# A change to a kernel

A Trainium2 kernel in Tile. Each change is traced through the code before it is run; then its result is given, and at the end why.

## The inputs

From the reference program:

~~~python
D_MODEL = 1024
BATCH = 1
SEQ = 512
DEPTH = 2
N_MIXERS = 2
CONV_CHANNELS = D_MODEL
CONV_WIDTH = 31
HEAD_DIM = 64
HEADS_PER_GROUP = 4
DILATION_PAIRS = ((128, 1), (512, 4), (2048, 16))
N_GROUPS = len(DILATION_PAIRS)
N_HEADS = N_GROUPS * HEADS_PER_GROUP
D_ATTN = N_HEADS * HEAD_DIM
N_BUCKETS = 32
REL_MAX_DISTANCE = 2048
D_FF = -(-8 * D_MODEL // (3 * 256)) * 256
EPS = 1e-6
N_CONV_LAYERS = (DEPTH + 1) // 2
N_ATTN_LAYERS = DEPTH // 2
NEG_INF = -1e30
DEPTH_2 = 1
RET_HEADS = 8
DSA_HEADS = 8
RET_WIDTH = RET_HEADS * HEAD_DIM
DSA_WIDTH = DSA_HEADS * HEAD_DIM
MIX_WIDTH = RET_WIDTH + DSA_WIDTH
IDX_HEADS = 8
IDX_DIM = 64
TOPK_MAX = 256
RET_CHUNK = 128
Q_BLOCK = 128
D_FF_2 = 2816
CONV_WIDTH_2 = 3
ROPE_THETA = 10000.0
IN_SIZES = (RET_WIDTH, RET_WIDTH, RET_WIDTH, RET_WIDTH,
            DSA_WIDTH, HEAD_DIM, HEAD_DIM,
            IDX_HEADS * IDX_DIM, IDX_DIM, IDX_HEADS)
_drawn_inputs = setup_inputs
def setup_inputs(seed=0):
    out = dict(first_inputs(seed))
    for name, value in second_inputs(seed + 1).items():
        if name != "x":
            out[name + "_2"] = value
    return out
def setup_inputs(seed=0):
    import zlib
    import numpy as np
    out = dict(_drawn_inputs(seed))
    spreads = {}
    factors = {'conv_b_pw1': 2.685,
     'conv_ln_b': 3.103,
     'mix_norm_post_2': 3.507,
     'ffn_norm_pre_2': 3.483,
     'ffn_norm_post_2': 5.084,
     'conv_b_2': 7.058}
    for name, (base, spread) in spreads.items():
        noise = np.random.default_rng([zlib.crc32(name.encode()), seed]).standard_normal(out[name].shape)
        drawn = base * np.exp(spread * noise) if base else spread * noise
        out[name] = __import__('jax').numpy.asarray(drawn.astype(out[name].dtype))
    for name, factor in factors.items():
        out[name] = (out[name] * factor).astype(out[name].dtype)
    return out
~~~

## The kernel

This version passes the check below. Parts that the changes do not touch are left out, as marked.

~~~python
import math
import numpy as np
import concourse.bass as bass
import concourse.tile as tile
from concourse import mybir
F32 = mybir.dt.float32
F32R = mybir.dt.float32r
AF = mybir.ActivationFunctionType
ALU = mybir.AluOpType
AX = mybir.AxisListType
PSUM = bass.MemoryType.PSUM
P = 128
T = 512
D = 1024
KD = D // P
FF = 2816
MF = FF // P
HALF = MF // 2
EPS = 1e-6
NEG = -1e30
CW = 31
HD = 64
DIL = ((128, 1), (512, 4), (2048, 16))
NRET = 8
ACC = ALU.add
MUL = ALU.mult
SUB = ALU.subtract
UW = CW - 1 + T + 1
PE_GROUPS = [0, 0, 0, 4, 8, 8, 8, 8]
VEC = {}
def _layout():
    o = 0
    for n, w in (("nm0", 8), ("nf0", 8), ("nm1", 8), ("nf1", 8), ("fin", 8), ("bpw1", 16), ("wdw", 8 * CW), ("wdq", 8 * 32), ("bdw", 8),
                 ("lng", 8), ("lnb", 8), ("bpw2", 8), ("pre2", 8), ("post2", 8), ("fpre2", 8), ("fpost2", 8),
                 ("cw", 3 * 2 * MF), ("cb", 2 * MF)):
        VEC[n] = (o, w)
        o += w
    return o
NV = _layout()
def t5_bucket(dist):
    n = np.maximum(dist, 0)
    nf = np.maximum(n, 1).astype(np.float32)
    large = 16 + (np.log(nf / np.float32(16)) / np.float32(math.log(2048 / 16)) * np.float32(16)).astype(np.int32)
    return np.where(n < 16, n, np.minimum(large, 31))
def const_arrays():
    c = {}
    c["ident"] = np.eye(P, dtype=np.float32)
    c["quad"] = np.ascontiguousarray(np.tile(np.eye(32, dtype=np.float32), (4, 1)))
    c["anti"] = np.ascontiguousarray(np.eye(P, dtype=np.float32)[::-1])
    oh = np.zeros((32, 3, 384), np.float32)
    inv = np.full((4, 3, 384), 8 * NEG, np.float32)
    e = np.arange(383)
    dist = 255 - e
    for g, (w, d) in enumerate(DIL):
        step = 4 if g == 2 else 1
        ok = (dist >= 0) & (dist <= (128 if g == 0 else 127)) & (dist % step == 0)
        b = t5_bucket(dist * d // step)
        for i in np.nonzero(ok)[0]:
            oh[b[i], g, i] = 1.0
            inv[:, g, i] = 0.0
    c["onehot"] = oh
    c["inval"] = inv
    return c
def block2_consts():
    c = {}
    inv = 10000.0 ** (-np.arange(0, HD, 2, dtype=np.float32) / HD)
    ang = np.arange(T, dtype=np.float32)[:, None] * inv[None, :].astype(np.float32)
    cos, sin = np.cos(ang).T.astype(np.float32), np.sin(ang).T.astype(np.float32)
    c["ropeC"] = np.ascontiguousarray(np.tile(cos, (4, 1)))
    c["ropeS"] = np.ascontiguousarray(np.concatenate([-sin, sin, -sin, sin], 0))
    lg = np.log(1.0 - 2.0 ** (-5.0 - np.arange(NRET, dtype=np.float64)))
    pos = np.arange(P)
    diff = pos[None, :] - pos[:, None]
    dec = np.where(diff >= 0, np.exp(lg[:, None, None] * np.maximum(diff, 0)), 0.0) * HD ** -0.5
    order = [0, 2, 4, 6, 1, 3, 5, 7]
    c["decT"] = np.ascontiguousarray(dec[order].transpose(1, 0, 2)).astype(np.float32)
    head = np.arange(P) // HD
    c["bdiag"] = (head[:, None] == head[None, :]).astype(np.float32)
    xi = np.exp(lg[:, None] * (pos + 1.0)[None, :])
    c["xi"] = np.stack([xi[2 * k + head] for k in range(4)], 1).astype(np.float32)
    c["zeta"] = np.ascontiguousarray((np.exp(lg[:, None] * (P - 1.0 - pos)[None, :]) * HD ** -0.5).T).astype(np.float32)
    gc = np.exp(lg * P)
    c["gamC"] = np.stack([gc[2 * k + head] for k in range(4)], 1).astype(np.float32)
    i = np.arange(P)
    c["causal"] = np.where(i[None, :] <= i[:, None], 0.0, 8 * NEG).astype(np.float32)
    return c
def _units_m(w, pad=None):
    k, n = w.shape
    return np.ascontiguousarray(w.reshape(k // P, P, n // P, P).transpose(2, 1, 0, 3)).reshape(n // P, P, k)
def _units_pair(a, b):
    ua, ub = _units_m(a), _units_m(b)
    return np.ascontiguousarray(np.stack([ua, ub], 1)).reshape(-1, P, a.shape[0])
def _units_down(w):
    k, n = w.shape
    blk = w.reshape(2, HALF, P, 2, 512).transpose(0, 3, 1, 2, 4).reshape(2, 2 * HALF // 2, 2, P, 512)
    return np.ascontiguousarray(blk.transpose(0, 1, 3, 2, 4)).reshape(2, HALF, P, 1024)
def _cols(v):
    return np.ascontiguousarray(v.reshape(-1, P).T)
def prep(inp):
    f = lambda n: np.asarray(inp[n])
    a = {}
    a["xT"] = np.ascontiguousarray(f("x")[0].T).reshape(KD, P, T)
    w = f("conv_w_pw1")[0]
    a["w_pw1"] = _units_pair(w[:, :D], w[:, D:])
    a["w_pw2"] = _units_m(f("conv_w_pw2")[0])
    for l in range(2):
        a[f"w_gu{l}"] = _units_pair(f("ffn_w_gate")[l], f("ffn_w_up")[l])
        a[f"w_dn{l}"] = _units_down(f("ffn_w_down")[l])
    w = f("attn_w_qkv")[0]
    qc, kc, vc = w[:, :768], w[:, 768:1536], w[:, 1536:]
    qk = np.concatenate([x[:, g * 256:(g + 1) * 256] for g in range(3) for x in (qc, kc)], 1)
    a["w_qk"] = _units_m(qk)
    v = vc.reshape(2, 4, P, 3, 256).transpose(3, 0, 2, 1, 4)
    a["w_v"] = np.ascontiguousarray(v).reshape(6, P, 1024)
# ... lines 115 to 119 left out
    a["w_f2"] = _units_m(np.concatenate([ik, ak, iq] + qk + [rg, aq], 1))
    a["w_ia"] = np.ascontiguousarray(np.concatenate([iw, av], 1).reshape(KD, P, 72).transpose(1, 0, 2)).reshape(1, P, 576)
    a["w_rv"] = np.ascontiguousarray(rv.reshape(4, 2, P, 512).transpose(0, 2, 1, 3)).reshape(4, P, 1024)
    a["w_out2"] = _units_m(f("w_out_2")[0])
# ... lines 124 to 127 left out
    def put(n, x):
        o, wd = VEC[n]
        vec[:, o:o + wd] = x
# ... lines 131 to 135 left out
    put("bpw1", _cols(f("conv_b_pw1")[0]))
    put("wdw", f("conv_w_dw")[0].reshape(CW, KD, P).transpose(2, 1, 0).reshape(P, -1))
    w = np.concatenate([f("conv_w_dw")[0], np.zeros((1, D), np.float32)], 0)
    put("wdq", w.reshape(8, 4, KD, 4, 32).transpose(1, 4, 2, 3, 0).reshape(P, -1))
    put("bdw", _cols(f("conv_b_dw")[0]))
    put("lng", _cols(f("conv_ln_g")[0]))
    put("lnb", _cols(f("conv_ln_b")[0]))
# ... lines 143 to 153 left out
class Kern:
    def __init__(self, tc, A, O, stop=None):
        self.tc, self.nc, self.A, self.O, self.stop = tc, tc.nc, A, O, stop
        self.NR, self.NH = 3, 5
    def weight_order(self):
        A = self.A
        u = []
        def all_of(n, lo=0, hi=None):
            for i in range(lo, A[n].shape[0] if hi is None else hi):
                u.append(A[n][i])
        all_of("w_pw1")
        all_of("w_pw2")
        def ffn(l):
            for h in range(2):
                all_of(f"w_gu{l}", h * 2 * HALF, (h + 1) * 2 * HALF)
                for i in range(HALF):
                    u.append(A[f"w_dn{l}"][h, i])
        ffn(0)
        all_of("w_qk", 0, 8)
# ... lines 173 to 185 left out
    def start_stream(self):
        self.units = self.weight_order()
        self.upos = 0
        self.ready = []
    def _prep_unit(self):
        if self.upos >= len(self.units):
            return
        src = self.units[self.upos]
# ... lines 194 to 196 left out
        raw = self.wp.tile([P, 1024], F32, tag="raw", name="raw", bufs=self.NR)
        nc.sync.dma_start(raw[:, :n], src)
        h = self.wp.tile([P, 1024], F32R, tag="wh", name="wh", bufs=self.NH)
        nc.scalar.activation(h[:, :n], raw[:, :n], AF.Copy)
        lo = self.wp.tile([P, 1024], F32R, tag="wl", name="wl", bufs=self.NH)
        nc.vector.tensor_tensor(lo[:, :n], raw[:, :n], h.bitcast(F32)[:, :n], op=SUB)
        self.ready.append((h, lo))
    def unit(self):
        self._prep_unit()
        return self.ready.pop(0)
    def v(self, name, i):
        o = VEC[name][0] + i
        return self.vec[:, o:o + 1]
    def tmp(self, name="t", dt=F32, bufs=None, cols=T):
        return self.tp.tile([P, cols], dt, tag=name, name=name, **({} if bufs is None else {"bufs": bufs}))
    def psb(self, shape=None, name="mm"):
        return self.pp.tile(shape or [P, T], F32, tag="mm", name=name, bufs=6)
    def aux(self, shape=None, name="aux"):
        return self.pp.tile(shape or [P, T], F32, tag="aux", name=name, bufs=2)
    def mm3(self, ps, lh, ll, rh, rl, start, stop):
        nc = self.nc
        nc.tensor.matmul(ps, lh, rh, start=start, stop=False)
        nc.tensor.matmul(ps, lh, rl, start=False, stop=False)
        nc.tensor.matmul(ps, ll, rh, start=False, stop=stop)
    def split(self, src, h, l):
        self.nc.scalar.activation(h, src, AF.Copy)
        self.nc.vector.tensor_tensor(l, src, h.bitcast(F32), op=SUB)
    def prod_m(self, nm, rh, rl, evac, first=4, K=KD):
        i = 0
        while i < nm:
            g = first if i == 0 else 1
            ws = [self.unit() for _ in range(g)]
            ps = [self.psb() for _ in range(g)]
            for k in range(K):
                for j in range(g):
                    s = slice(k * P, (k + 1) * P)
                    self.mm3(ps[j], ws[j][0][:, s], ws[j][1][:, s], rh[k], rl[k], k == 0, k == K - 1)
            for j in range(g):
                evac(i + j, ps[j])
            i += g
    def sq_start(self):
        self.sqacc = [None, None]
    def sq_add(self, src, which=0):
        nc = self.nc
        acc = self.sqacc[which]
        s = self.tmp("sq", bufs=2) if acc is not None else self.tmp("sqacc", bufs=2)
        nc.scalar.activation(s, src, AF.Square)
        if acc is None:
            self.sqacc[which] = s
        else:
            nc.gpsimd.tensor_tensor(acc, acc, s, op=ACC)
    def colsum(self, acc, ps):
        for b in range(4):
            self.nc.tensor.matmul(ps[:, b:b + 1], acc[:, b * P:(b + 1) * P], self.ones[:, 0:1], start=True, stop=True)
    def rstd_of(self, ps, n=4, dim=D):
        nc = self.nc
        m = self.sp.tile([P, n], F32, tag="ms", name="ms", bufs=2)
        nc.vector.tensor_scalar(m, ps, 1.0 / dim, EPS, op0=MUL, op1=ACC)
        r = self.sp.tile([P, n], F32, tag="rs", name="rs", bufs=4)
        nc.gpsimd.tensor_tensor(r, m, self.mhalf[:, 0:1].to_broadcast([P, n]), op=ALU.pow)
        return r
    def tok_bcast(self, r, out=None):
        nc = self.nc
        ps = self.aux()
        for b in range(4):
            nc.tensor.matmul(ps[:, b * P:(b + 1) * P], r[:, b:b + 1].to_broadcast([P, P]), self.ident, start=True,
                             stop=True)
        if out is None:
            out = self.tmp("rstdB", bufs=2)
        nc.scalar.activation(out, ps, AF.Copy)
        return out
    def rms_finish(self):
        ps = self.aux()
        self.colsum(self.sqacc[0], ps)
        r = self.rstd_of(ps[:, 0:4])
        return r, self.tok_bcast(r)
    def feed(self, c, gname):
        nc = self.nc
        g = self.v(gname, c)
        h = self.ap.tile([P, T], F32R, tag="xh", name="xh")
        l = self.ap.tile([P, T], F32R, tag="xl", name="xl")
        nc.scalar.activation(h, self.x[c], AF.Copy, scale=g)
        nc.vector.scalar_tensor_tensor(l, self.x[c], g, h.bitcast(F32), op0=MUL, op1=SUB)
        self.xh[c], self.xl[c] = h, l
        self.sq_add(self.x[c])
    def ffn_tail(self, gate, up, mids):
        nc = self.nc
        mid = self.tmp("t")
        nc.vector.tensor_tensor(mid, gate, up, op=MUL)
        h = self.mp.tile([P, T], F32R, tag="mh", name="mh")
        l = self.mp.tile([P, T], F32R, tag="ml", name="ml")
        self.split(mid, h, l)
        mids.append((h, l))
    def ffn(self, chunk_fn, last_fn, first):
        nc = self.nc
        for half in range(2):
            mids = self.mids = []
            self.half = half
            self.prod_m(2 * HALF, self.xh, self.xl, chunk_fn, first=first if half == 0 else 1)
            cur = None
            nb = 0
            for grp in range(2):
                ps = [self.psb() for _ in range(4)]
                for k in range(HALF):
                    if nb % 2 == 0:
                        cur = self.unit()
                    o = (nb % 2) * 512
                    nb += 1
                    for j in range(4):
                        s = slice(o + j * P, o + (j + 1) * P)
                        self.mm3(ps[j], cur[0][:, s], cur[1][:, s], mids[k][0], mids[k][1], k == 0, k == HALF - 1)
                for j in range(4):
                    last_fn(grp * 4 + j, ps[j], half)
    def ffn1_chunk(self, i, ps):
        nc = self.nc
        t = self.tmp("t")
        nc.vector.tensor_tensor(t, ps, self.rB, op=MUL)
        if i % 2 == 0:
            s = self.tmp("sg", bufs=2)
            nc.scalar.activation(s, t, AF.Silu)
            self.gate = s
        else:
            self.ffn_tail(self.gate, t, self.mids)
    def ffn_last(self, after):
        def f(c, ps, half):
            self.nc.vector.tensor_tensor(self.x[c], ps, self.x[c], op=ACC)
            if half == 1:
                after(c)
        return f
    def conv_layer(self):
        nc = self.nc
        tc = self.tc
        with tc.tile_pool(name="conv", bufs=1) as cp:
            a_t, us, self.U, self.W = {}, {}, {}, {}
            def pw1(i, ps):
                c = i // 2
                t = self.tmp("t")
                if i == 0:
                    self.r0, self.rB = self.rms_finish()
                nc.vector.tensor_tensor(t, ps, self.rB, op=MUL)
                if i % 2 == 0:
                    a_t[c] = t
                    return
                s = self.tmp("sg", bufs=2)
                nc.scalar.activation(s, t, AF.Sigmoid, bias=self.v("bpw1", 8 + c))
                u = cp.tile([P, UW], F32, tag="u", name="u", bufs=6)
                nc.vector.memset(u[:, :CW - 1], 0.0)
                nc.vector.memset(u[:, UW - 1:], 0.0)
                nc.vector.scalar_tensor_tensor(u[:, CW - 1:UW - 1], a_t[c], self.v("bpw1", c), s, op0=ACC, op1=MUL)
                us[c] = u
                if PE_GROUPS[c]:
                    self.shifts(c, u, cp)
            self.prod_m(16, self.xh, self.xl, pw1, first=2)
            vs = {}
            self.lsq = []
            for c in range(KD):
                self.dw(c, us[c], cp, vs)
            self.ln(vs, cp)
            def pw2(c, ps):
                nc.vector.scalar_tensor_tensor(self.x[c], ps, self.v("bpw2", c), self.x[c], op0=ACC, op1=ACC)
                self.feed(c, "nf0")
            self.sq_start()
            yh, yl = self.yh, self.yl
            self.prod_m(8, yh, yl, pw2, first=4)
    def shifts(self, c, u, cp):
        nc = self.nc
        scr = self.dp.tile([P, UW], F32, name=f"uscr{c}")
        nc.sync.dma_start(scr, u)
        U = cp.tile([P, 4, UW - 3], F32, tag="U", name="U", bufs=3)
        for s in range(4):
            src = scr[:, s:s + UW - 3].rearrange("(r c) i -> c r i", r=4)
            nc.sync.dma_start(U[32 * s:32 * s + 32], src)
        W = cp.tile([P, 32, 32], F32, tag="W", name="W", bufs=2)
        o = VEC["wdq"][0] + 32 * c
        nc.gpsimd.tensor_tensor(W, self.quad[:, None, :].to_broadcast([P, 32, 32]),
                                self.vec[:, o:o + 32, None].to_broadcast([P, 32, 32]), op=MUL)
        self.U[c], self.W[c] = U, W
    def wtap(self, c, j):
        o = VEC["wdw"][0] + c * CW + j
        return self.vec[:, o:o + 1]
    def dw(self, c, u, cp, vs):
        nc = self.nc
        ng = PE_GROUPS[c]
        vt = cp.tile([P, T], F32, tag=f"v{c}", name=f"v{c}")
        ps = None
        if ng:
            ps = self.psb()
            U, W = self.U[c], self.W[c]
            for g in range(ng):
                for r in range(4):
                    nc.tensor.matmul(ps[32 * r:32 * r + 32, :], W[:, 8 * r + g], U[:, r, 4 * g:4 * g + T], start=g == 0,
                                     stop=g == ng - 1)
        j = 4 * ng
        if j < CW:
            nc.vector.tensor_scalar(vt, u[:, j:j + T], self.wtap(c, j), self.v("bdw", c), op0=MUL, op1=ACC)
            j += 1
            while j < CW:
                nc.vector.scalar_tensor_tensor(vt, u[:, j:j + T], self.wtap(c, j), vt, op0=MUL, op1=ACC)
                j += 1
            if ps is not None:
                nc.vector.tensor_tensor(vt, ps, vt, op=ACC)
        if c == 0:
            pm = self.aux()
            nc.tensor.matmul(pm, self.onesP, vt, start=True, stop=True)
            self.sh = cp.tile([P, T], F32, tag="shift", name="shift")
            nc.scalar.activation(self.sh, pm, AF.Copy, scale=1.0 / P)
        if ng * 4 >= CW:
            nc.vector.scalar_tensor_tensor(vt, ps, self.v("bdw", c), self.sh, op0=ACC, op1=SUB)
        else:
            nc.vector.tensor_tensor(vt, vt, self.sh, op=SUB)
        vs[c] = vt
        q = self.tmp("sq", bufs=2)
        if c == 0:
            q = cp.tile([P, T], F32, tag="qacc", name="qacc")
        nc.scalar.activation(q, vt, AF.Square)
        if c == 0:
            self.qacc = q
            self.vacc = cp.tile([P, T], F32, tag="vacc", name="vacc")
            nc.scalar.activation(self.vacc, vt, AF.Copy)
        elif c < 6:
            nc.gpsimd.tensor_tensor(self.vacc, self.vacc, vt, op=ACC)
            nc.gpsimd.tensor_tensor(self.qacc, self.qacc, q, op=ACC)
        else:
            self.lsq.append((vt, q))
    def ln(self, vs, cp):
        nc = self.nc
        ps = self.aux()
        parts = [(self.vacc, self.qacc)] + self.lsq
        for i in range(2):
            for b in range(4):
                for n, pair in enumerate(parts):
                    nc.tensor.matmul(ps[:, 4 * i + b:4 * i + b + 1], pair[i][:, b * P:(b + 1) * P], self.ones[:, 0:1],
                                     start=n == 0, stop=n == len(parts) - 1)
        st = self.sp.tile([P, 8], F32, tag="lnst", name="lnst")
        nc.vector.tensor_scalar(st, ps[:, 0:8], 1.0 / D, None, op0=MUL)
        m2 = self.sp.tile([P, 4], F32, tag="lnm2", name="lnm2")
        nc.vector.tensor_tensor(m2, st[:, 0:4], st[:, 0:4], op=MUL)
        var = self.sp.tile([P, 4], F32, tag="lnvar", name="lnvar")
        nc.vector.scalar_tensor_tensor(var, st[:, 4:8], EPS, m2, op0=ACC, op1=SUB)
        r = self.sp.tile([P, 4], F32, tag="rs", name="rs", bufs=4)
        nc.gpsimd.tensor_tensor(r, var, self.mhalf[:, 0:1].to_broadcast([P, 4]), op=ALU.pow)
        muB = self.tok_bcast(st[:, 0:4], cp.tile([P, T], F32, name="muB"))
        rB = self.tok_bcast(r, cp.tile([P, T], F32, name="rB2"))
        warm = self.sp.tile([P, 1], F32, name="warm")
        nc.scalar.activation(warm, self.ones, AF.Silu)
        self.yh, self.yl = {}, {}
        for c in range(KD):
            t = self.tmp("t")
            nc.vector.tensor_tensor(t, vs[c], muB, op=SUB)
            nc.vector.tensor_tensor(t, t, rB, op=MUL)
            s = self.tmp("sg", bufs=2)
            nc.scalar.activation(s, t, AF.Silu, scale=self.v("lng", c), bias=self.v("lnb", c))
            h = self.ap.tile([P, T], F32R, tag="xh", name="yh")
            l = self.ap.tile([P, T], F32R, tag="xl", name="yl")
            self.split(s, h, l)
            self.yh[c], self.yl[c] = h, l
    def attn_bias(self, bp):
        nc, A = self.nc, self.A
        rel = bp.tile([32, 12], F32, name="rel")
        nc.scalar.dma_start(rel, A["rel"])
        oh = bp.tile([32, 3, 384], F32, name="onehot")
        nc.scalar.dma_start(oh, A["onehot"])
        inv = bp.tile([4, 3, 384], F32, name="inval")
        nc.scalar.dma_start(inv, A["inval"])
        self.fr = self.dp.tile([12, 384], F32, name="fr")
        for g in range(3):
            ps = self.aux([P, T])
            nc.tensor.matmul(ps[0:4, 0:384], rel[:, g * 4:(g + 1) * 4], oh[:, g], start=True, stop=True)
            f = bp.tile([4, 384], F32, tag="frow", name="frow", bufs=2)
            nc.vector.scalar_tensor_tensor(f, ps[0:4, 0:384], 8.0, inv[:, g], op0=MUL, op1=ACC)
            nc.scalar.dma_start(self.fr[g * 4:(g + 1) * 4, :], f)
    def bias_tiles(self, bp):
        nc, A = self.nc, self.A
        anti = bp.tile([P, P], F32, name="anti")
        nc.gpsimd.dma_start(anti, A["anti"])
        self.bias = []
        for g in range(3):
            lo = 0 if g == 0 else 128
            n = 256 - lo
            bt = bp.tile([P, 4, n], F32, name=f"bias{g}")
            for h in range(4):
                hk = self.tmp("t")
                row = self.fr[g * 4 + h]
                src = bass.AP(row.tensor, row.offset + lo, [[1, P], [1, n]])
                nc.gpsimd.dma_start(hk[:, :n], src)
                ps = self.aux()
                nc.tensor.matmul(ps[:, :n], anti, hk[:, :n], start=True, stop=True)
                nc.vector.tensor_copy(bt[:, h], ps[:, :n])
            self.bias.append(bt)
    def tok_view(self, ap, g):
        return ap.rearrange("(b p) c -> p b c", p=P) if g == 0 else ap.rearrange("(p b) c -> p b c", b=4)
    def perm(self, ap):
        return ap.rearrange("p (i r) -> p r i", r=4)
    def qk_evac(self, g, kind, pair, ps):
        nc = self.nc
        if g == 0:
            nat = self.tmp("t")
            nc.vector.tensor_tensor(nat, ps, self.rB, op=MUL)
        else:
            nat = self.tmp("t")
            nc.vector.tensor_tensor(nat.rearrange("p (r i) -> p r i", r=4), self.perm(ps), self.perm(self.rB), op=MUL)
        bp = self.bp
        out = []
        if kind == 0:
            for hh in range(2):
                a, b = (slice(0, 64), slice(64, 128)) if hh == 0 else (slice(64, 128), slice(0, 64))
                q = bp.tile([P, T], F32R, tag="qs", name="qs", bufs=5)
                nc.scalar.activation(q[a], nat[a], AF.Copy)
                nc.vector.tensor_tensor(q[b], nat[a], q[a].bitcast(F32), op=SUB)
                out.append(q)
            self.qs[g, pair] = out
        else:
            kl = bp.tile([P, T], F32R, tag="kl", name="kl", bufs=2)
            for hh in range(2):
                a, b = (slice(0, 64), slice(64, 128)) if hh == 0 else (slice(64, 128), slice(0, 64))
                kh = bp.tile([P, T], F32R, tag="khh", name="khh", bufs=5)
                nc.scalar.activation(kh[a], nat[a], AF.Copy)
                nc.scalar.activation(kh[b], nat[a], AF.Copy)
                nc.vector.tensor_tensor(kl[a], nat[a], kh[a].bitcast(F32), op=SUB)
                out.append(kh)
            self.ks[g, pair] = (out, kl)
    def scores(self, g, h):
        nc, bp = self.nc, self.bp
        pair, hh = divmod(h, 2)
        q = self.qs[g, pair][hh]
        khs, kl = self.ks[g, pair]
        kh = khs[hh]
        a = slice(0, 64) if hh == 0 else slice(64, 128)
# ... lines 525 to 527 left out
        for t in range(nb):
            ps = self.psb()
            pt = bp.tile([P, T], F32, tag="pr", name="pr", bufs=12)
            tiles.append(pt)
            for i in range(T // per):
                n = t * 2 + i if g == 0 else i
                lo = 128 if (g == 0 and n == 0) else 0
                o = slice(i * per + lo, (i + 1) * per)
                ksl = slice((n - 1) * P + lo, (n + 1) * P) if g == 0 else slice(n * P, (n + 1) * P)
                qsl = slice(n * P, (n + 1) * P)
                nc.tensor.matmul(ps[:, o], q[:, qsl], kh[:, ksl], start=True, stop=False)
                nc.tensor.matmul(ps[:, o], q[a, qsl], kl[a, ksl], start=False, stop=True)
            for i in range(T // per):
                n = t * 2 + i if g == 0 else i
                lo = 128 if (g == 0 and n == 0) else 0
                o = slice(i * per + lo, (i + 1) * per)
                nc.vector.tensor_tensor_reduce(pt[:, o], ps[:, o], self.bias[g][:, h, lo:], 0.125, -3e38, ALU.add, ALU.max,
                                               self.st[:, g, n, 0, h:h + 1])
        nm = self.sp.tile([P, 4], F32, tag="nm", name="nm", bufs=4)
        nc.vector.tensor_scalar(nm, self.st[:, g, :, 0, h], -1.0, None, op0=MUL)
        for t in range(nb):
            for i in range(T // per):
                n = t * 2 + i if g == 0 else i
                lo = 128 if (g == 0 and n == 0) else 0
                o = slice(i * per + lo, (i + 1) * per)
                nc.scalar.activation(tiles[t][:, o], tiles[t][:, o], AF.Exp, bias=nm[:, n:n + 1],
                                     accum_out=self.st[:, g, n, 1, h:h + 1])
        self.prob[g, h] = tiles
    def v_proj(self, g):
        nc = self.nc
        w = [self.unit() for _ in range(2)]
        vt = self.bp.tile([P, 4, 256], F32, tag="vt", name="vt", bufs=2)
        def stat(t, b):
            return t[:, b * P:(b + 1) * P] if g == 0 else self.perm(t)[:, b, :]
        for b in range(4):
            if b % 2 == 0:
                ps = self.psb()
            o = ps[:, (b % 2) * 256:(b % 2) * 256 + 256]
            for k in range(KD):
                wh, wl = w[k // 4]
                s = slice((k % 4) * 256, (k % 4) * 256 + 256)
                xh, xl = stat(self.xh[k], b), stat(self.xl[k], b)
                nc.tensor.matmul(o, xh, wh[:, s], start=k == 0, stop=False)
                nc.tensor.matmul(o, xh, wl[:, s], start=False, stop=False)
                nc.tensor.matmul(o, xl, wh[:, s], start=False, stop=k == KD - 1)
            if b % 2 == 1:
                for i in range(2):
                    nc.scalar.activation(vt[:, b - 1 + i], ps[:, i * 256:(i + 1) * 256], AF.Copy,
                                         scale=self.rperm[g][:, b - 1 + i:b + i])
        self.vt[g] = vt
    def combine(self):
        nc, sp = self.nc, self.sp
        sc = self.dp.tile([T, 24], F32, name="stats")
# ... lines 581 to 583 left out
        cb = sp.tile([P, 2, 4, 24], F32, name="cb")
# ... lines 585 to 587 left out
        m = sp.tile([P, 8, 4], F32, name="cm")
        nc.vector.tensor_tensor(m, c[:, :, 0, 0], c[:, :, 1, 0], op=ALU.max)
        nc.vector.tensor_tensor(m, m, c[:, :, 2, 0], op=ALU.max)
        e = sp.tile([P, 3, 8, 4], F32, name="ce")
# ... lines 592 to 594 left out
        d = sp.tile([P, 3, 8, 4], F32, name="cd")
# ... lines 596 to 599 left out
        rc = sp.tile([P, 8, 4], F32, name="crc")
        nc.vector.reciprocal(rc, d[:, 0])
        self.cw = []
        for g in range(3):
            o = 4 * min(g, 1)
            w = sp.tile([P, 4, 4], F32, name=f"cw{g}")
            nc.vector.tensor_tensor(w, e[:, g, o:o + 4], rc[:, o:o + 4], op=MUL)
            self.cw.append(w)
    def pv(self, g, pair):
        nc, bp = self.nc, self.bp
        cur, prev = [], []
        for hh in range(2):
            tiles = self.prob[g, 2 * pair + hh]
            ps = self.psb()
            for n in range(4):
                src = tiles[n // 2][:, (n % 2) * 256 + 128:(n % 2) * 256 + 256] if g == 0 else tiles[0][:, n * P:(n + 1) * P]
                nc.tensor.transpose(ps[:, n * P:(n + 1) * P], src, self.ident)
            pc = bp.tile([P, T], F32, tag="pT", name="pT", bufs=4)
            nc.scalar.activation(pc, ps, AF.Copy)
            cur.append(pc)
            if g == 0:
                ps = self.psb()
# ... lines 622 to 624 left out
                pc = bp.tile([P, T], F32, tag="pT", name="pT", bufs=4)
                nc.vector.tensor_copy(pc[:, P:], ps[:, P:])
                prev.append(pc)
        po = self.psb()
        v = self.vt[g]
        for n in range(4):
            for hh in range(2):
                h = 2 * pair + hh
                o = po[:, n * P + hh * 64:n * P + hh * 64 + 64]
                two = g == 0 and n > 0
                nc.tensor.matmul(o, cur[hh][:, n * P:(n + 1) * P], v[:, n, h * 64:h * 64 + 64], start=True, stop=not two)
                if two:
                    nc.tensor.matmul(o, prev[hh][:, n * P:(n + 1) * P], v[:, n - 1, h * 64:h * 64 + 64], start=False,
                                     stop=True)
        ob = bp.tile([P, T], F32, tag="ob", name="ob", bufs=2)
        nc.scalar.activation(ob, po, AF.Copy)
        self.ob[g, pair] = ob
    def o_out(self, g, pair):
        nc = self.nc
        ob = self.ob[g, pair]
        w = self.cw[g][:, :, 2 * pair:2 * pair + 2, None].to_broadcast([P, 4, 2, 64])
        obv = ob.rearrange("p (n h d) -> p n h d", n=4, h=2)
        nc.vector.tensor_tensor(obv, obv, w, op=MUL)
# ... lines 648 to 650 left out
        h = self.ap.tile([P, T], F32R, tag="xh", name="oh")
        l = self.ap.tile([P, T], F32R, tag="xl", name="ol")
        if g == 0:
            self.split(pt, h, l)
        else:
            self.split(pt.rearrange("p (r i) -> p r i", r=4), self.perm(h), self.perm(l))
        self.oh[2 * g + pair], self.ol[2 * g + pair] = h, l
    def attention_layer(self):
        nc, tc = self.nc, self.tc
        self.qs, self.ks, self.prob, self.vt, self.oh, self.ol, self.ob = {}, {}, {}, {}, {}, {}, {}
        with tc.tile_pool(name="attn", bufs=1) as bp:
            self.bp = bp
            self.r0, self.rB = self.rms_finish()
            rscr = self.dp.tile([T, 1], F32, name="rscr")
            nc.sync.dma_start(rscr.rearrange("(b p) c -> p b c", p=P), self.r0[:, :, None])
            t = self.sp.tile([P, 4, 1], F32, name="rperm")
# ... lines 667 to 669 left out
            self.st = self.sp.tile([P, 3, 4, 2, 4], F32, name="st")
            def evac(i, ps):
                g, kind, pair = i // 4, (i // 2) % 2, i % 2
                self.qk_evac(g, kind, pair, ps)
            def scores(g):
                for h in range(4):
                    self.scores(g, h)
# ... lines 677 to 694 left out
            def last(c, ps):
                nc.vector.tensor_tensor(self.x[c], ps, self.x[c], op=ACC)
                self.feed(c, "nf1")
            oh, ol = dict(self.oh), dict(self.ol)
            self.prod_m(8, oh, ol, last, first=4, K=6)
    def between(self, c):
        nc = self.nc
        self.sq_add(self.x[c])
        nc.scalar.activation(self.x[c], self.x[c], AF.Copy, scale=self.v("fin", c))
        g = self.v("pre2", c)
        h = self.ap.tile([P, T], F32R, tag="xh", name="xh")
        l = self.ap.tile([P, T], F32R, tag="xl", name="xl")
        nc.scalar.activation(h, self.x[c], AF.Copy, scale=g)
        nc.vector.scalar_tensor_tensor(l, self.x[c], g, h.bitcast(F32), op0=MUL, op1=SUB)
        self.xh[c], self.xl[c] = h, l
        self.sq_add(self.x[c], 1)
    def b2_norm(self):
        nc = self.nc
        ps = self.aux()
# ... lines 714 to 716 left out
        m = self.sp.tile([P, 4], F32, name="b2m")
# ... lines 718 to 720 left out
        self.r12 = self.sp.tile([P, 4], F32, name="r12")
        nc.vector.tensor_tensor(self.r12, r1, r2, op=MUL)
        self.rB = self.tok_bcast(self.r12)
        r1B = self.tok_bcast(r1)
        for c in range(KD):
            nc.gpsimd.tensor_tensor(self.x[c], self.x[c], r1B, op=MUL)
    def slot(self, name="sl", dt=F32):
        return self.bp.tile([P, T], dt, tag="slot", name=name, bufs=26)
    def rope(self, ps, out):
        nc, bp = self.nc, self.bp
        raw = bp.tile([P, T], F32, tag="rp", name="rp", bufs=3)
        nc.scalar.activation(raw, ps, AF.Copy)
        sw = bp.tile([P, T], F32, tag="rp", name="rp", bufs=3)
        for q in range(4):
            o = 32 * (q ^ 1)
            nc.gpsimd.dma_start(sw[32 * q:32 * q + 32, :], raw[o:o + 32, :])
        nc.vector.tensor_tensor(raw, raw, self.cr, op=MUL)
        nc.gpsimd.tensor_tensor(sw, sw, self.sr, op=MUL)
        nc.vector.tensor_tensor(out, raw, sw, op=ACC)
    def stack_q(self, nat):
        nc = self.nc
        out = []
        for hh in range(2):
            a, b = (slice(0, 64), slice(64, 128)) if hh == 0 else (slice(64, 128), slice(0, 64))
            q = self.slot("qs", F32R)
            nc.scalar.activation(q[a], nat[a], AF.Copy)
            nc.vector.tensor_tensor(q[b], nat[a], q[a].bitcast(F32), op=SUB)
            out.append(q)
        return out
    def f2_evac(self, i, ps):
        nc = self.nc
        if i == 0:
# ... lines 753 to 755 left out
            for hh in range(2):
# ... lines 757 to 761 left out
                nc.vector.tensor_tensor(kl[b], nat[a], kh[a].bitcast(F32), op=SUB)
                self.kk.append((kh, kl))
        elif i < 5 or i >= 17:
            nat = self.tmp("t")
            self.rope(ps, nat)
            (self.iq if i < 5 else self.aq).extend(self.stack_q(nat))
        elif i < 13:
            c, k = divmod(i - 5, 2)
            t = self.slot("rqk")
            self.rope(ps, t)
            (self.rk if k else self.rq).append(t)
        else:
            t = self.tmp("t")
            nc.vector.tensor_tensor(t, ps, self.rB, op=MUL)
            s = self.slot("gate")
            nc.scalar.activation(s, t, AF.Silu)
            self.sg.append(s)
    def ia_proj(self):
        nc, bp = self.nc, self.bp
        wh, wl = self.unit()
        ps = self.psb()
        for b in range(4):
            o = ps[:, b * 72:(b + 1) * 72]
            for k in range(KD):
                s = slice(k * 72, (k + 1) * 72)
                xh, xl = self.xh[k][:, b * P:(b + 1) * P], self.xl[k][:, b * P:(b + 1) * P]
                nc.tensor.matmul(o, xh, wh[:, s], start=k == 0, stop=False)
                nc.tensor.matmul(o, xh, wl[:, s], start=False, stop=False)
                nc.tensor.matmul(o, xl, wh[:, s], start=False, stop=k == KD - 1)
        self.iw = bp.tile([P, 4, 8], F32, name="iw")
        self.av = bp.tile([P, 4, 64], F32, name="av")
# ... lines 793 to 796 left out
    def rv_proj(self):
        nc = self.nc
        ps = [self.psb() for _ in range(4)]
        for k in range(KD):
            if k % 2 == 0:
                wh, wl = self.unit()
            s = slice((k % 2) * 512, (k % 2) * 512 + 512)
            for b in range(4):
                xh, xl = self.xh[k][:, b * P:(b + 1) * P], self.xl[k][:, b * P:(b + 1) * P]
                nc.tensor.matmul(ps[b], xh, wh[:, s], start=k == 0, stop=False)
                nc.tensor.matmul(ps[b], xh, wl[:, s], start=False, stop=False)
                nc.tensor.matmul(ps[b], xl, wh[:, s], start=False, stop=k == KD - 1)
        self.rv = []
        for b in range(4):
            v = self.slot("rv")
            nc.scalar.activation(v, ps[b], AF.Copy, scale=self.r12[:, b:b + 1])
            self.rv.append(v)
    def index(self):
        nc, bp = self.nc, self.bp
# ... lines 816 to 818 left out
        for tb in range(1, 4):
            work.append(bp.tile([P, (tb + 1) * P], F32, name=f"isc{tb}"))
        for h in range(8):
            q = self.iq[h]
            for tb in range(1, 4):
                n = (tb + 1) * P
                w = work[tb - 1]
                ps = self.psb()
                nc.tensor.matmul(ps[:, :n], q[:, tb * P:(tb + 1) * P], kh[:, :n], start=True, stop=False)
                nc.tensor.matmul(ps[:, :n], q[:, tb * P:(tb + 1) * P], kl[:, :n], start=False, stop=True)
                r = self.tmp("t")
                nc.scalar.activation(r[:, :n], ps[:, :n], AF.Relu)
# ... lines 831 to 837 left out
        for r in range(16):
            for tb in range(1, 4):
                w = work[tb - 1]
                m8 = self.sp.tile([P, 8], F32, tag="m8", name="m8", bufs=4)
                nc.vector.max(m8, w)
                nc.vector.match_replace(w, m8, w, -3e38)
        for tb in range(1, 4):
            w = work[tb - 1]
            nc.vector.tensor_scalar(w, w, -2.9e38, 8 * NEG, op0=ALU.is_gt, op1=MUL)
            self.sel.append(w)
    def retention(self):
        nc, bp, sp = self.nc, self.bp, self.sp
        R = None
        self.ro = []
        for n in range(4):
# ... lines 853 to 859 left out
            for q in range(2):
                ps = self.psb()
                for i in range(4):
                    a = slice(q * 64, q * 64 + 64)
                    nc.tensor.matmul(ps[:, i * P:(i + 1) * P], self.rk[i][a, tok], self.rq[i][a, tok], start=True, stop=True)
                s = self.slot("sT")
                nc.vector.tensor_tensor(s, ps, self.decT[:, 4 * q:4 * q + 4].rearrange("p h c -> p (h c)"), op=MUL)
                sT.append(s)
            if n < 3:
                pk = self.psb()
# ... lines 870 to 875 left out
                for c in range(4):
                    s = slice(c * P, (c + 1) * P)
                    nc.tensor.matmul(pst[:, s], kz[:, s], self.rv[n][:, s], start=True, stop=True)
            po = self.psb()
            for c in range(4):
                s = slice(c * P, (c + 1) * P)
                if n > 0:
                    nc.tensor.matmul(po[:, s], rqx[:, s], R[:, s], start=True, stop=False, skip_group_check=True)
                for h in (2 * c, 2 * c + 1):
                    nc.tensor.matmul(po[:, h * HD:(h + 1) * HD], sT[h % 2][:, c * P:(c + 1) * P],
                                     self.rv[n][:, h * HD:(h + 1) * HD], start=n == 0, stop=True, skip_group_check=True)
            if n < 3:
                Rn = self.slot("R")
# ... lines 889 to 894 left out
                R = Rn
# ... lines 896 to 898 left out
            ss = sp.tile([P, 8], F32, tag="rss", name="rss", bufs=2)
# ... lines 900 to 902 left out
            nc.vector.tensor_tensor(o.rearrange("p (h d) -> p h d", h=8), po.rearrange("p (h d) -> p h d", h=8),
                                    rs[:, :, None].to_broadcast([P, 8, HD]), op=MUL)
            self.ro.append(o)
    def mix_out(self, o, n, base, gate):
        nc = self.nc
# ... lines 908 to 921 left out
    def dsa_s(self, tb):
# ... lines 923 to 925 left out
        m = sp.tile([P, 8], F32, tag="dm", name="dm", bufs=2)
        den = sp.tile([P, 8], F32, tag="dden", name="dden", bufs=2)
        nm = sp.tile([P, 8], F32, tag="dnm", name="dnm", bufs=2)
        pr = []
        for h in range(8):
            q = self.aq[h]
            ps = self.psb()
            nc.tensor.matmul(ps[:, :n], q[:, tb * P:(tb + 1) * P], kh[:, :n], start=True, stop=False)
            nc.tensor.matmul(ps[:, :n], q[:, tb * P:(tb + 1) * P], kl[:, :n], start=False, stop=True)
            p = self.slot("pr")
            nc.vector.tensor_tensor_reduce(p[:, :n], ps[:, :n], self.sel[tb], 0.125, -3e38, ALU.add, ALU.max, m[:, h:h + 1])
            nc.vector.tensor_scalar(nm[:, h:h + 1], m[:, h:h + 1], -1.0, None, op0=MUL)
            nc.scalar.activation(p[:, :n], p[:, :n], AF.Exp, bias=nm[:, h:h + 1], accum_out=den[:, h:h + 1])
            pr.append(p)
        rd = sp.tile([P, 8], F32, tag="drd", name="drd", bufs=2)
        nc.vector.reciprocal(rd, den)
# ... lines 942 to 962 left out
    def mix2(self):
        nc, tc, A = self.nc, self.tc, self.A
        with tc.tile_pool(name="mix2", bufs=1) as bp:
            self.bp = bp
            for nme, at, shape in (("decT", "decT", [P, 8, P]), ("xi", "xi", [P, 4, P]), ("zeta", "zeta", [P, 8]),
                                   ("gamC", "gam", [P, 4]), ("bdiag", "bdiag", [P, P]), ("causal", "causal", [P, P]), ("ropeC", "cr", [P, T]),
                                   ("ropeS", "sr", [P, T])):
                t = bp.tile(shape, F32, name=nme)
# ... lines 971 to 987 left out
            for c in range(KD):
                self.oh[c] = self.ap.tile([P, T], F32R, tag="xh", name="oh")
                self.ol[c] = self.ap.tile([P, T], F32R, tag="xl", name="ol")
            nxt = self.dsa_s(0)
            for n in range(4):
                self.mix_out(self.ro[n], n, 0, True)
            for tb in range(4):
                cur = nxt
# ... lines 996 to 998 left out
            if self.stop in ("ret", "att"):
                for c in range(KD):
                    k = c % 4 + (4 if self.stop == "att" else 0)
                    nc.vector.tensor_tensor(self.x[c], self.oh[k].bitcast(F32), self.ol[k].bitcast(F32), op=ACC)
# ... lines 1003 to 1005 left out
            def last(c, ps):
                y = self.slot("y")
                nc.scalar.activation(y, ps, AF.Copy)
                self.sq_add(ps)
                ys[c] = y
            self.prod_m(8, self.oh, self.ol, last, first=4)
            r, rB = self.rms_finish()
            self.sq_start()
            for c in range(KD):
                self.post(c, ys[c], rB, "post2")
                self.feed(c, "fpre2")
    def post(self, c, y, rB, g):
        nc = self.nc
        nc.vector.scalar_tensor_tensor(y, y, self.v(g, c), rB, op0=MUL, op1=MUL)
        nc.vector.tensor_tensor(self.x[c], self.x[c], y, op=ACC)
    def ffn2(self):
        nc, tc = self.nc, self.tc
        with tc.tile_pool(name="mid2", bufs=11) as self.mp, tc.tile_pool(name="y2", bufs=8) as yp:
# ... lines 1024 to 1026 left out
            def chunk(i, ps):
                m = self.half * HALF + i // 2 + (MF if i % 2 else 0)
                cw = self.vec[:, VEC["cw"][0] + 3 * m:VEC["cw"][0] + 3 * m + 3]
                pad = yp.tile([P, 2 + T], F32, tag="pad", name="pad", bufs=2)
                nc.vector.memset(pad[:, 0:2], 0.0)
                nc.vector.tensor_tensor(pad[:, 2:], ps, self.rB, op=MUL)
                t = self.tmp("t")
                nc.scalar.activation(t, pad[:, 0:T], AF.Identity, scale=cw[:, 0:1], bias=self.v("cb", m))
                nc.vector.scalar_tensor_tensor(t, pad[:, 1:T + 1], cw[:, 1:2], t, op0=MUL, op1=ACC)
                nc.vector.scalar_tensor_tensor(t, pad[:, 2:T + 2], cw[:, 2:3], t, op0=MUL, op1=ACC)
# ... lines 1037 to 1042 left out
            def last(c, ps, half):
                if half == 0:
                    ys[c] = yp.tile([P, T], F32, name="y")
                    nc.scalar.activation(ys[c], ps, AF.Copy)
                else:
                    nc.vector.tensor_tensor(ys[c], ps, ys[c], op=ACC)
                    self.sq_add(ys[c])
            self.ffn(chunk, last, 4)
            r, rB = self.rms_finish()
            for c in range(KD):
                self.post(c, ys[c], rB, "fpost2")
                nc.sync.dma_start(self.O["outT"][c], self.x[c])
    def start(self):
        nc, A = self.nc, self.A
        self.vec = self.cp.tile([P, NV], F32, name="vec")
        nc.sync.dma_start(self.vec[:, 0:8], A["vec"][:, 0:8])
        self.ones = self.cp.tile([P, 1], F32, name="ones")
        nc.vector.memset(self.ones, 1.0)
        self.onesP = self.cp.tile([P, P], F32, name="onesP")
        nc.vector.memset(self.onesP, 1.0)
        self.mhalf = self.cp.tile([P, 1], F32, name="mhalf")
# ... lines 1064 to 1067 left out
        for c in range(KD):
            t = self.cp.tile([P, T], F32, name=f"x{c}")
            nc.sync.dma_start(t, A["xT"][c])
            self.x.append(t)
            self.feed(c, "nm0")
            if c < 2:
# ... lines 1074 to 1077 left out
        self.ident = self.cp.tile([P, P], F32, name="ident")
        nc.gpsimd.dma_start(self.ident, A["ident"])
        self.quad = self.cp.tile([P, 32], F32, name="quad")
        nc.gpsimd.dma_start(self.quad, A["quad"])
    def dump(self):
        for c in range(KD):
            self.nc.scalar.dma_start(self.O["outT"][c], self.x[c])
    def run(self):
        tc, nc = self.tc, self.nc
        with tc.tile_pool(name="const", bufs=1) as self.cp, tc.tile_pool(name="w", bufs=1) as self.wp, \
                tc.tile_pool(name="act", bufs=8) as self.ap, tc.tile_pool(name="tmp", bufs=3) as self.tp, \
                tc.tile_pool(name="small", bufs=1) as self.sp, tc.tile_pool(name="ps", bufs=1, space=PSUM) as self.pp, \
                tc.tile_pool(name="dram", bufs=1, space=bass.MemoryType.DRAM) as self.dp:
# ... lines 1091 to 1095 left out
            with tc.tile_pool(name="b0", bufs=1) as bp:
                self.attn_bias(bp)
            with tc.tile_pool(name="mid", bufs=12) as self.mp:
# ... lines 1099 to 1106 left out
            with tc.tile_pool(name="mid1", bufs=12) as self.mp:
# ... lines 1108 to 1116 left out
_NAMES = ["x", "norm_mix", "norm_ffn", "final_norm", "conv_w_pw1", "conv_b_pw1", "conv_w_dw", "conv_b_dw", "conv_ln_g",
# ... lines 1118 to 1120 left out
def kernel(**inputs):
# ... lines 1122 to 1126 left out
    for name, a in laid.items():
        a = np.ascontiguousarray(a)
        arrays[f"in_{name}_dram"] = a
        A[name] = nc.dram_tensor(f"in_{name}_dram", a.shape, mybir.dt.from_np(a.dtype), kind="ExternalInput").ap()
    out = nc.dram_tensor("out_0_dram", (KD, P, T), F32, kind="ExternalOutput").ap()
# ... lines 1132 to 1137 left out
~~~

## The check

Each version is built for the chip and then run in the instruction-level simulator with its race detector on. The run must end, and the outputs must be finite and agree with the reference within bounds. A version can fail by a data race, a semaphore race, a deadlock, NaN or inf, wrong values, a read of memory that it has not written, or a refusal by the build. The simulator fills memory that was never written with NaN and refuses most reads of bytes that still belong to an earlier tile. Tile gives a tile its slot at its first write; tiles of one tag take their slots in the order in which the code first writes them, while other ready work may be reordered; a deadlock over slots is found when the kernel is built. The race detector takes semaphore waits and drains, with what follows from them, as order. Queue order serves between TensorE's matmuls and transposes, except in the row-tile case below; on another engine it does not order a compute instruction's write after an earlier compute instruction's read, whatever the distance. It also counts as data races, when nothing orders them, two engines on one PSUM bank and 32-partition quadrant, reads included; two matmuls from different row tiles of one tiling mode into one bank and quadrant; and two Pool instructions in which different Q7 cores both read or both write the same 16 partitions, the cores being counted from each operand's start partition. A wait on an engine's compute instruction covers its earlier compute instructions. Most reads of SBUF or PSUM bytes last written under another tensor's name are refused, padding included.

## Change 1, to the kernel above

~~~diff
--- before.py
+++ after.py
@@ -26,7 +26,7 @@
 MUL = ALU.mult
 SUB = ALU.subtract
 UW = CW - 1 + T + 1
-PE_GROUPS = [0, 0, 0, 4, 8, 8, 8, 8]
+PE_GROUPS = [8, 0, 0, 2, 6, 8, 8, 8]
 VEC = {}
 def _layout():
     o = 0
@@ -346,10 +346,11 @@
                 us[c] = u
                 if PE_GROUPS[c]:
                     self.shifts(c, u, cp)
+                if c == 2:
+                    self.dw(0, us[0], cp, vs)
+            vs = {}
             self.prod_m(16, self.xh, self.xl, pw1, first=2)
-            vs = {}
-            self.lsq = []
-            for c in range(KD):
+            for c in range(1, KD):
                 self.dw(c, us[c], cp, vs)
             self.ln(vs, cp)
             def pw2(c, ps):
@@ -413,20 +414,19 @@
             self.qacc = q
             self.vacc = cp.tile([P, T], F32, tag="vacc", name="vacc")
             nc.scalar.activation(self.vacc, vt, AF.Copy)
-        elif c < 6:
+        elif c < KD - 1:
             nc.gpsimd.tensor_tensor(self.vacc, self.vacc, vt, op=ACC)
             nc.gpsimd.tensor_tensor(self.qacc, self.qacc, q, op=ACC)
         else:
-            self.lsq.append((vt, q))
+            self.lsq = (vt, q)
     def ln(self, vs, cp):
         nc = self.nc
         ps = self.aux()
-        parts = [(self.vacc, self.qacc)] + self.lsq
-        for i in range(2):
-            for b in range(4):
-                for n, pair in enumerate(parts):
+        for n, pair in enumerate(((self.vacc, self.qacc), self.lsq)):
+            for i in range(2):
+                for b in range(4):
                     nc.tensor.matmul(ps[:, 4 * i + b:4 * i + b + 1], pair[i][:, b * P:(b + 1) * P], self.ones[:, 0:1],
-                                     start=n == 0, stop=n == len(parts) - 1)
+                                     start=n + i + b == 0, stop=n == 1, skip_group_check=True)
         st = self.sp.tile([P, 8], F32, tag="lnst", name="lnst")
         nc.vector.tensor_scalar(st, ps[:, 0:8], 1.0 / D, None, op0=MUL)
         m2 = self.sp.tile([P, 4], F32, tag="lnm2", name="lnm2")
~~~

### Trace

1. Hunks in order.
- `PE_GROUPS` becomes `[8, 0, 0, 2, 6, 8, 8, 8]`. This alters the TensorE tap count for chunks 0, 3 and 4, the calls of `shifts`, and the use of tags `U` (3 slots), `W` (2 slots) and `mm` (6 banks).
- In `pw1`, `self.dw(0, us[0], cp, vs)` is called when `c == 2`. `vs = {}` moves ahead of `prod_m`, `self.lsq = []` goes, and the later loop starts at 1.
- In `dw`, chunk 6 now joins `vacc`/`qacc`, and `self.lsq` becomes one pair, from chunk 7.
- In `ln`, the part loop moves outermost, with `start=n + i + b == 0` and `skip_group_check=True`, all in one `aux` bank.

2. Name order in `conv_layer`. Is `vs` bound when `pw1` calls `dw`? `pw1` is a closure, and `vs = {}` runs before `self.prod_m(16, ...)`, so the name is bound by the first call. The test `if c == 2` stands after the even-index `return`, so it fires once, at i = 5. By then `us[0]` was set at i = 1 and `self.shifts(0, ...)` ran at i = 1, because `PE_GROUPS[0]` is 8. `self.U[0]` and `self.W[0]` therefore exist. `self.quad` is loaded in `start`, before this layer. This closes.

3. `dw(0)` by hand, with ng = 8.
- `vt = cp.tile([P, T], F32, tag="v0", ...)` is only a tile call and writes nothing.
- `ps = self.psb()`, then g = 0..7 and r = 0..3: `W[:, 8 * r + g]` reaches index 31 of 32. `U[:, r, 4 * g:4 * g + T]` ends at 28 + 512 = 540, and U's last dimension is UW − 3 = 543 − 3 = 540. This is in bounds.
- The four outputs for r lie at partitions 0, 32, 64 and 96 of one bank, each contracting over 128 partitions. They differ in column tile and not in row tile, and `start=g == 0` clears only the quadrant being written, as the Trainium skill's PSUM page states for a zero region.
- `j = 4 * ng` gives 32. `if j < CW` is 32 < 31, which is false. The whole block is skipped, including `nc.vector.tensor_scalar(vt, ...)`, the only writer of `vt` before the next lines.

4. Who writes `vt` before the next reader? The next block is `if c == 0:`, which is true. It issues `nc.tensor.matmul(pm, self.onesP, vt, start=True, stop=True)`, with `vt` as the moving operand over all 128 partitions and 512 columns. The first write of `vt` comes after it: `nc.vector.scalar_tensor_tensor(vt, ps, self.v("bdw", c), self.sh, op0=ACC, op1=SUB)`. That write itself needs `self.sh`, which is copied from `pm`. In program order the matmul therefore reads a tile that nothing has written.

5. Could an earlier write under the same name supply the bytes? Tag `v0` belongs to pool `conv`, has one slot, and is used only by chunk 0. `dw(0)` runs once, since the later loop is `range(1, KD)`. No other tile is named `v0`. Could reordering put the later write first? It cannot: the write depends on `self.sh`, which depends on `pm`, which depends on this read. The convolution sum exists only in `ps`, and nothing copies it to `vt`. The suspicion becomes the failure: memory that was never written is read, on every schedule.

6. How did the earlier version avoid it? With `PE_GROUPS[0]` equal to 0, j was 0, and `tensor_scalar` plus thirty `scalar_tensor_tensor` steps filled `vt` before the matmul. Chunks 5 to 7 with 8 groups skip the `c == 0` block and write `vt` first. Only the pair c = 0 and ng = 8 exposes the gap.

7. Chunks 3 and 4. For c = 3, ng = 2 and j = 8: the vector engine takes taps 8..30 and `ps` takes 0..7, joined by `tensor_tensor(vt, ps, vt)`. For c = 4, ng = 6 and j = 24, so vector taps 24..30 remain. In `wdq`, column group c holds 32 entries indexed 8·r + g, so smaller ng simply uses fewer of them. All 31 taps are covered once.

8. Slots of `U` and `W`. First writes now go 0, 3, 4, 5, 6, 7. U5 takes the slot of U0, freed by `dw(0)` at i = 5, before shift 5 is written in code. U6 waits for `dw(3)` and U7 for `dw(4)`, the same dependence that the earlier sequence 3, 4, 5, 6, 7 had. W4 waits for W0, read by `dw(0)`; W5 waits for W3. Can these stall the weight loads on the sync queue for ever? `dw(3)` needs its U and W tiles and a bank of `mm`. Its `psb` comes after the sixteen `pw1` banks in code, and those are freed by one evacuation each, which for chunk 6 writes a `u` slot: u6 takes u0's, now released by the store to `uscr0`. No cycle shows in printed lines.

9. The accumulator. Chunk 0 starts `qacc` and `vacc`; chunks 1..6 add on Pool; chunk 7 stays in `lsq` with `q` from tag `sq`. That is eight chunks, none lost. `self.lsq` is assigned before `ln` reads it.

10. `ln` and the PSUM bits. Does one `start` serve eight columns? For n = 0, i = 0, b = 0 the bank's bits are cleared over all four quadrants, since the output spans 128 partitions. The other seven n = 0 matmuls meet clear bits and overwrite columns 1..7. At n = 1 each column has its bit set and adds. This is the `first_mm` once-per-bank idiom that the PSUM page of the Trainium skill allows for disjoint columns. The sums come out right, and this suspicion closes.

11. Weighing. The reordered `ln` group, the slot changes and the moved call hold up. The read of `vt` in the `c == 0` matmul precedes every write of that tile and is certain on every schedule. NaN in `pm`, then in `sh` and everything after, would be its consequence, but the unwritten read itself is met first, whether it is reported at build or in simulation. The forecast is a failure by reading never-written memory, at chunk 0's mean matmul.

Verdict before the run: it reads memory that it has not written, or goes out of bounds (chance of passing: 2 in 100).

### Result

The version read memory that it had not written, or went out of bounds.

~~~text
RuntimeError: Attempt to read data for sbuf tensor v0_427 (id: 91) accessed memory that's uninitialized
~~~

## Trying a fix

Steps 3 to 5 found it: `v0_427` is chunk 0's `vt`, unwritten when the `self.onesP` matmul reads it, because `PE_GROUPS[0]` became 8. A repair must put the sum plus `bdw` into `vt` first; chunk 0 alone needs this, so an `elif` suffices.

~~~diff
--- before.py
+++ after.py
@@ -397,4 +397,6 @@
             if ps is not None:
                 nc.vector.tensor_tensor(vt, ps, vt, op=ACC)
+        elif c == 0:
+            nc.vector.tensor_scalar(vt, ps, self.v("bdw", c), None, op0=ACC)
         if c == 0:
             pm = self.aux()
~~~

All 512 columns of `vt` now hold `ps` plus bias before the matmul reads them. The later `scalar_tensor_tensor` writes the shifted sum again from `ps`, after `self.sh`, which depends on that read. No tile or bank is added. What remains is what the first fault hid: the single `start` in `ln`, whose matmuls must keep their order. It looks sound, so a pass is likely. Chance of passing: 82 in 100.

The patched version passed the check.

The run confirms that the whole change passes once chunk 0's sum and bias stand in `vt` before the mean is taken; the patched version was not run on a chip. The patch cures the fault and gives up no part of the change, but `vt` is computed from `ps` twice. The repair did not have to include `bdw`: `ps` alone in `vt` would also give the matmul a written operand, since the mean serves only as a shift and the later write adds the bias. That form was not run. Setting `PE_GROUPS[0]` to 7 would also give `vt` a writer, at the price of part of the change.

## Why change 1 failed

The deciding rule, that a read of memory never written is refused, comes from the check; the order of the read and the write comes from the code. Before the change, `PE_GROUPS[0]` of 0 protected these lines: taps 0 to 30 filled `vt` first.

On a chip `self.sh` would be a mean over leftover bytes. It is subtracted from every chunk, so with finite leftovers LayerNorm largely cancels it, at a cost in precision; a NaN or inf there would spread. Which occurs was not run.

The trace in hindsight. The forecast was right, and steps 3 to 5 decided it. Step 3 is false in "the only writer of `vt` before the next lines": the skipped block also holds `scalar_tensor_tensor` and `tensor_tensor` writes of `vt`. Step 8 is right that U6 waits for `dw(3)` and U7 for `dw(4)`, as in the earlier sequence; what is new is that U5 and W4, which had free slots, now wait for U0 and W0. Its words "sixteen `pw1` banks" are false: there are sixteen products over six `mm` slots. It is also false there that chunk 6's evacuation writes a `u` slot: the evacuation `nc.vector.tensor_tensor(t, ps, self.rB, op=MUL)` writes `t`, and later instructions write `u`. The first message says nothing of the `ln` flags of step 10; the patched version keeps them as the change made them, and it passed.

To carry over. When a per-chunk split constant moves all of a chunk's work to another engine, follow that chunk's index through every special branch and check that the tile read there still has a writer before the read.
